# A change to a kernel

A Trainium2 kernel in raw Bass. Each change is traced through the code before it is run; then its result is given, and at the end why.

## The inputs

From the reference program:

~~~python
D_MODEL = 1024
BATCH = 1
SEQ = 128
DEPTH = 1
DEC_BATCH = 1
DEC_SEQ = 256
PAST_LEN = 128
GRID_W = 64
EPS = 1e-6
N_MOD = 6
A_HEADS = 8
A_HEAD_DIM = 64
A_V_DIM = 2 * A_HEAD_DIM
A_QK_W = A_HEADS * 2 * A_HEAD_DIM
A_V_W = A_HEADS * A_V_DIM
Q_BLOCK = 128
ROPE_BASE = 10000.0
S_INNER = 2 * D_MODEL
S_HEADDIM = 64
S_HEADS = S_INNER // S_HEADDIM
S_GROUPS = 4
S_HPG = S_HEADS // S_GROUPS
S_STATE = 128
S_CONV = 3
S_CHUNK = 128
S_CONV_CH = S_INNER + 2 * S_GROUPS * S_STATE
N_EXPERTS = 16
EC_FACTOR = 2
D_FF = 2 * D_MODEL
IN_SIZES = (A_QK_W, A_QK_W, A_V_W, S_INNER, S_CONV_CH, 2 * S_HEADS, 2 * D_MODEL)
IN_SPLIT = tuple(sum(IN_SIZES[:i + 1]) for i in range(len(IN_SIZES) - 1))
IN_WIDTH = sum(IN_SIZES)
kernel_name = 'hybrid_diffattn_ssd_ec_diffusion_step'
~~~

The reference program's inputs, by name, type and shape:

~~~text
x_prompt: float32 [1, 128, 1024]
x_sample: float32 [1, 256, 1024]
cache_k: float32 [1, 1, 128, 8, 128]
cache_v: float32 [1, 1, 128, 8, 128]
state_ssd: float32 [1, 1, 2, 32, 64, 128]
c: float32 [1, 1024]
c_ctx: float32 [1024]
w_ada: float32 [1, 1024, 6144]
b_ada: float32 [1, 6144]
g_pre_mix: float32 [1, 1024]
g_post_mix: float32 [1, 1024]
g_pre_ffn: float32 [1, 1024]
g_post_ffn: float32 [1, 1024]
w_in: float32 [1, 1024, 10304]
lam_q1: float32 [1, 64]
lam_k1: float32 [1, 64]
lam_q2: float32 [1, 64]
lam_k2: float32 [1, 64]
w_subln: float32 [1, 128]
conv_w: float32 [1, 3, 3072]
conv_b: float32 [1, 3072]
dt_bias: float32 [1, 2, 32]
a_log: float32 [1, 2, 32]
d_skip: float32 [1, 32]
w_ssd_norm: float32 [1, 2048]
w_o_attn: float32 [1, 1024, 1024]
w_o_ssd: float32 [1, 2048, 1024]
w_out: float32 [1, 1024, 1024]
w_router: float32 [1, 1024, 16]
w_gate: float32 [1, 16, 1024, 2048]
w_up: float32 [1, 16, 1024, 2048]
w_down: float32 [1, 16, 2048, 1024]
~~~

## The kernel

This version passes the check below. Parts that the changes do not touch are left out, as marked.

~~~python
import math
from contextlib import ExitStack
import numpy as np
import concourse.bass as bass
from concourse import mybir
F32 = mybir.dt.float32
U32 = mybir.dt.uint32
ALU = mybir.AluOpType
ACT = mybir.ActivationFunctionType
AX = mybir.AxisListType
P = 128
NT = 3
NTOK = NT * P
D = 1024
KT = D // P
EPS = 1e-6
CW = 512
A_HEADS, A_HD, A_VD = 8, 64, 128
S_INNER, S_HEADS, S_HD, S_GROUPS, S_STATE = 2048, 32, 64, 4, 128
S_HPG = S_HEADS // S_GROUPS
NE, CAP_P, CAP_S, D_FF = 16, 16, 32, 2048
CAP = CAP_P + CAP_S
HALF = P // 2
GE = 4
# ... lines 25 to 30 left out
FF_SLOTS = 6
C_ID, C_ON, C_TF, C_TB, C_COS, C_SIN, C_IO, C_END = 0, 128, 256, 384, 512, 768, 1024, 1026
HEAD_ORDER = np.arange(P).reshape(2, 2, 2, A_HD // 4).transpose(0, 2, 1, 3).reshape(P)
# ... lines 34 to 54 left out
EC = 12
def by_partition(block):
    return block.reshape(KT, P, -1).transpose(1, 0, 2).reshape(P, -1)
def lay_out_small(inputs):
    def col(name):
        return np.asarray(inputs[name], np.float32).reshape(-1, P).T
    def row(name):
        return np.tile(np.asarray(inputs[name], np.float32).reshape(1, -1), (P, 1))
    vectors = np.concatenate(
        [col(n) for n in ("b_ada", "g_pre_mix", "g_post_mix", "g_pre_ffn", "g_post_ffn", "c_ctx", "c",
                          "conv_w", "conv_b", "w_ssd_norm", "w_subln")]
        + [row(n) for n in ("dt_bias", "a_log", "d_skip")], axis=1)
    lam = np.concatenate([row(n) for n in ("lam_q1", "lam_k1", "lam_q2", "lam_k2")], axis=1)
    x = np.concatenate([np.asarray(inputs["x_prompt"])[0], np.asarray(inputs["x_sample"])[0]])
    x_cm = x.reshape(NTOK, KT, P).transpose(2, 1, 0).reshape(P, KT * NTOK)
    h0 = np.asarray(inputs["state_ssd"])[0, 0].reshape(2, S_GROUPS, S_HPG * S_HD, S_STATE).transpose(0, 1, 3, 2)
    ck = np.asarray(inputs["cache_k"])[0, 0].transpose(2, 1, 0)[HEAD_ORDER]
    return {n: np.ascontiguousarray(a) for n, a in
            (("vectors", vectors), ("lam", lam), ("x_cm", x_cm), ("h0_cm", h0), ("ck_cm", ck))}
def lay_out_weights(inputs):
    mixer = np.empty((len(MIXER_CHUNKS), P, KT * CW), np.float32)
    for n, (_, name, c, k, _) in enumerate(MIXER_CHUNKS):
        block = np.asarray(inputs[name])[0, k * D:(k + 1) * D, c:c + CW]
        if name == "w_in" and c < V0:
            block = block.reshape(D, CW // P, P)[:, :, HEAD_ORDER].reshape(D, CW)
        mixer[n] = by_partition(block)
    gate, up, down = (np.asarray(inputs[n])[0] for n in ("w_gate", "w_up", "w_down"))
    expert = np.empty((NE, EC // 2, P, 2, KT * CW), np.float32)
# ... lines 83 to 92 stand in the diff
                block = (gate, up)[q][e][:, u * CW:(u + 1) * CW]
            elif c < 8:
                block = (gate, up)[u % 2][e][:, u // 2 * D + q * CW:u // 2 * D + (q + 1) * CW]
            elif not e:
                block = down[e][q * D:(q + 1) * D, (u - 4) * CW:(u - 3) * CW]
            else:
                block = down[e][(u - 4) * D:(u - 3) * D, q * CW:(q + 1) * CW]
            expert[e, u, :, q] = by_partition(block)
    dt = by_partition(np.asarray(inputs["w_in"])[0][:, DT0:DT0 + 64])
    return {"mixer_chunks": mixer, "expert_chunks": expert, "dt_columns": np.ascontiguousarray(dt)}
def shape_constants():
    c = np.zeros((P, C_END), np.float32)
    i = np.arange(P)
    c[:, C_ID:C_ID + P] = np.eye(P)
    c[:, C_TF:C_TF + P] = i[:, None] <= i[None, :]
    c[:, C_TB:C_TB + P] = i[:, None] >= i[None, :]
    half, nf = A_HD // 2, A_HD // 4
    c[:, C_ON:C_ON + P] = 1.0
    tok = np.arange(2 * P)
    pos = np.stack([tok // 64, tok % 64]).astype(np.float32)
    inv = np.power(np.float32(10000.0), -np.arange(nf, dtype=np.float32) / np.float32(nf)).astype(np.float32)
    axis = (i % half) // nf
    sign = np.where(i % A_HD < half, -1.0, 1.0)[:, None]
# ... lines 116 to 121 left out
class Count:
    def __init__(self, eng, sem):
        self.eng, self.sem, self.n = eng, sem, 0
    def do(self, ins):
        self.n += 1
        return ins.then_inc(self.sem, 1)
    def settle(self):
        self.eng.wait_ge(self.sem, self.n)
def build(nc, t_in, t_out, consts, scratch):
    ctx = ExitStack()
    with ctx:
        arena = ctx.enter_context(nc.sbuf_tensor("arena", [P, 53184], F32))
        psum = ctx.enter_context(nc.psum_tensor("psum", [P, 8, 512], F32))
        sems = {}
        def sem(name):
            if name not in sems:
                sems[name] = ctx.enter_context(nc.semaphore(name))
            return sems[name]
# ... lines 140 to 149 left out
        slots = [at(16 * s, KT, CW) for s in range(FF_SLOTS)]
        slot_pairs = [at(32 * s, 2, KT * CW) for s in range(FF_SLOTS // 2)]
        cst = at(96, C_END)
        ident, tri_f, tri_b = cst[:, C_ID:C_ID + P], cst[:, C_TF:C_TF + P], cst[:, C_TB:C_TB + P]
# ... lines 154 to 208 left out
        vT = at(162, 4, D)
# ... lines 210 to 220 left out
        x = at(110, NT, D)
        hT = at(122, 16, HALF)
        xe = at(126, KT, HALF)
# ... lines 224 to 233 left out
        y = at(134, NT, D)
# ... lines 235 to 240 left out
        xe0 = at(162, KT, GE, HALF)
        stage_s, stage_p = at(146, D), at(150, D)
        sq_out = at(166, D)
# ... lines 244 to 248 left out
        Gb = at(170, 2, D)
        xeT = at(178, KT, NE - GE, CAP)
        Gt_p, Gt_s = at(196, 4, P), at(198, 4, 2 * P)
        diag = at(203.75, 2, 4, P)
        yg = at(178, NT, D)
        mod_rows = at(89.25, 2, CW)
        weight_slot = {0: slots[0], 1: slots[1], 2: slots[2], 3: slots[3], "a": slots[4], "b": at(134, KT, CW),
                       "c": early_6}
        last_sq = at(32, 2, NT, CW)
        mixer_w, expert_w, dt_cols = t_in["mixer_chunks"], t_in["expert_chunks"], t_in["dt_columns"]
# ... lines 259 to 280 left out
        TILES = (1, 2, 0)
        pieces = [("index", "s"), ("index", "p"), ("turn", 0), ("turn", 1), ("turn", 2)]
        pieces += [("xe_s", k) for k in range(KT)] + [("xe_p", n) for n in range(KT // 2)]
        beside_experts = {(n // 6, n % 6): p for n, p in enumerate(pieces, 4)}
        n_dispatch = len(beside_experts)
        beside_experts.update({(NE - 3 + n // 2, 1 + 3 * (n % 2)): ("gate", n) for n in range(4)})
        piece_no = {p: n for n, (_, p) in enumerate(sorted(beside_experts.items()))}
        def y_sq(t, half):
            n = {0: 44, 1: 28, 2: 30}[t] + half
            return stat[:, n:n + 1]
        FIRST_PAIR = 11
        def place(n):
            if n == 15:
                return "ff_early6", 2, early_6
            s_, count = ((n - 9) % FF_SLOTS, 2) if n < 15 else ((n - 16) % FF_SLOTS, 3)
            return f"ff_slot{s_}", count, slots[s_]
        def pair_place(m):
            return (m - FIRST_PAIR) % (FF_SLOTS // 2), (m - FIRST_PAIR) // (FF_SLOTS // 2) + 1
        def combine_banks(g):
            return (0, 2, 7), (1, 3, 5) if g == NE // GE - 1 else (4, 5, 6)
        def hidden_banks(e, u):
# ... lines 302 to 308 stand in the diff
            n_p, n_x, n_f, n_t = [0], [0], [0], [0]
            x_ring = [4, 4, 0]
            AT["chunk_end"] = {}
            def p_written():
                pe.wait_ge(sem("p_free"), n_p[0])
            def x_written():
                pe.wait_ge(sem("x_free"), n_x[0])
            def p_bank(k=1):
                n = n_p[0]
                n_p[0] += k
                if n + k > 4:
                    pe.wait_ge(sem("p_free"), n + k - 4)
                return psum[:, n % 4] if k == 1 else None
            def p_done(mm):
                mm.then_inc(sem("p_ready"), 1)
            def x_bank():
                n = n_x[0]
                n_x[0] += 1
# ... lines 327 to 329 left out
                return psum[:, first + (n - since) % size]
# ... lines 331 to 365 left out
            def ada(n, b):
                w = chunk("ada", n)
                for k in range(KT):
                    q = k % 4
                    mm = pe.matmul(b[32 * q:32 * q + 32, :], cond[:, k, :], w[:, k, :], start=k < 4, stop=k >= 4,
                                   tile_position=(0, 32 * q))
                return mm
            def ada_cm(j):
                pe.wait_ge(sem(ada_at[j][0]), ada_at[j][1])
                b = x_bank()
                for ct in range(4):
                    row = late_row if j == 11 else mod_rows[:, j % 2]
                    mm = pe.transpose(b[:, ct * P:(ct + 1) * P], row[:, ct * P:(ct + 1) * P], ident)
# ... lines 379 to 386 left out
            def transposes(blocks):
                b = x_bank()
                at_ = 0
                for src in blocks:
                    rows, width = src.shape[0], int(np.prod(src.shape[1:]))
                    mm = pe.transpose(b[0:width, at_:at_ + rows], src, ident[0:rows, 0:rows])
# ... lines 393 to 460 left out
            def side(item):
# ... lines 462 to 466 left out
                elif item[0] == "z":
# ... lines 468 to 526 left out
            for j in range(2):
                n0 = n_p[0]
                p_bank(4)
                for k2 in range(2):
# ... lines 531 to 535 left out
                    for ct in range(4):
                        for k in range(KT):
                            mm = pe.matmul(psum[:, (n0 + ct) % 4, 0:NTOK], w[:, k, ct * P:(ct + 1) * P],
# ... lines 539 to 548 left out
            def fill(kind, n):
# ... lines 550 to 552 left out
                b = psum[:, 4]
# ... lines 554 to 586 left out
            def scores(i):
# ... lines 588 to 594 left out
                for m in range(2):
                    r = slice(m * A_HD, (m + 1) * A_HD)
                    mm = pe.matmul(psum[:, (n + m) % 4, 0:kn], qT[r, h, t * P:(t + 1) * P],
                                   kT[r, h, k0:k0 + kn], start=True, stop=True)
                    p_done(mm)
            def out_of_attn(ct, ks):
                w = chunk("o_attn", ct // 4)
                for k in ks:
                    mm = pe.matmul(psum[:, o_bank[ct], 0:NTOK], w[:, k, ct % 4 * P:(ct % 4 + 1) * P], oTa[:, k, :],
# ... lines 604 to 672 left out
            def x_to_cm(t, j):
                pe.wait_ge(sem("xnew_ready"), 2 * TILES.index(t) + j + 1)
# ... lines 675 to 685 left out
            def mixer_out(t, j, between={}):
                w_o = chunk("out", j)
                n = 2 * TILES.index(t) + j
# ... lines 689 to 698 left out
                if t == TILES[-1]:
# ... lines 700 to 750 left out
            for half in range(2):
                b = p_bank() if half else x_bank()
                for q in range(4):
                    k = 4 * half + q
                    mm = pe.matmul(b[:, q * HALF:(q + 1) * HALF], x[:, 0, k * P:(k + 1) * P], S0_p, start=True, stop=True)
                (p_done if half else x_done)(mm)
# ... lines 757 to 760 left out
            def piece(kind, n):
                number = piece_no[kind, n]
                if number:
                    pe.wait_ge(sem("piece_free"), number)
                b = psum[:, 7]
# ... lines 766 to 769 left out
                elif kind == "turn" and n < 2:
                    for q in range(4):
                        j, t = 2 * n + q // 2, q % 2
                        mm = pe.transpose(b[:, q * P:(q + 1) * P], SG_s[:, t, j * P:(j + 1) * P], ident)
                elif kind == "turn":
                    for j in range(NE // GE):
                        mm = pe.transpose(b[:, j * P:(j + 1) * P],
                                          SG_p[:, GE * j:GE * (j + 1), :].rearrange("p e c -> p (e c)"), ident)
                elif kind == "xe_s":
# ... lines 779 to 781 left out
                elif kind == "xe_p":
                    m_ = (NE - GE) * CAP_P
                    for q in range(2):
                        k = 2 * n + q
                        mm = pe.matmul(b[:, q * m_:(q + 1) * m_], x[:, 0, k * P:(k + 1) * P], S_p, start=True, stop=True)
                else:
                    pe.wait_ge(sem("diag2_ready"), 4 * (n + 1))
                    mm = pe.matmul(b[:, :], ones, diag[:, n % 2].rearrange("p q r -> p (q r)"), start=True, stop=True)
                mm.then_inc(sem("piece_ready"), 1)
            def piece_after(e, u):
                if (e, u) in beside_experts:
                    piece(*beside_experts[e, u])
            def combine(g, half):
                final = g == NE // GE - 1
                pe.wait_ge(sem("stage_written"), 17 + half if final else GE * g + 5)
                if final and half:
                    pe.wait_ge(sem("staged"), 1)
                if not half and not final:
                    pe.wait_ge(sem("piece_free"), n_dispatch)
# ... lines 801 to 811 stand in the diff
                def h_to_cm(j):
                    pe.wait_ge(sem("h_done"), j + 3)
                    pe.wait_ge(sem("hT_done"), j + 1)
                    for a in range(2):
                        mm = pe.transpose(psum[:, 4, a * P:(a + 1) * P], h_sb[:, j % 2, a * P:(a + 1) * P], ident)
                    mm.then_inc(sem("hT_psum"), 1)
                for c in range(EC):
                    if c == 8:
                        h_to_cm(3)
                        pe.wait_ge(sem("hT_done"), 5)
                    if c in (6, 7, 8):
                        pe.wait_ge(sem(f"ff_early{c}"), 16 if c == 6 else 32)
                        w = early_6
                    elif c < 6:
                        pe.wait_ge(sem(f"ff_slot{c}"), 16)
                        w = slots[c]
                    else:
                        name, count, w = place(c)
                        pe.wait_ge(sem(name), 16 * count)
                    if c < 8:
                        j, up = c // 2, c % 2
                        bank, src, k0 = 2 * up + j % 2, x_in, 0
                        if not up:
                            pe.wait_ge(sem("h_done"), j + 1)
                    else:
                        j, up = (c - 8) // 2, c % 2
                        bank, src, k0 = 5 + j, hT, KT * up
                    opens, closes = c < 8 or not up, c < 8 or up
                    for k in range(KT):
# ... lines 841 to 849 left out
                        for q in range(2):
                            mm = pe.matmul(psum[HALF * q:HALF * (q + 1), bank, 0:2 * P], src[:, k0 + k, :],
                                           w_k[:, 2 * P * q:2 * P * (q + 1)], start=bool(opens and k == 0),
                                           stop=bool(closes and k == KT - 1), tile_position=(0, HALF * q))
                    if c < 8:
                        mm.then_inc(sem("gu_ready" if up else "ff_used"), 1)
                        if up and j:
                            h_to_cm(j - 1)
                    else:
                        mm.then_inc(sem(f"d_ready{j}" if up else "ff_used"), 1)
                    if up:
                        piece_after(0, c // 2)
            def unit(m):
                if m >= FIRST_PAIR:
                    p, count = pair_place(m)
                    pe.wait_ge(sem(f"ff_pair{p}"), 16 * count)
                    return slots[2 * p], slots[2 * p + 1]
                for n in (2 * m, 2 * m + 1):
                    name, count, _ = place(n)
                    pe.wait_ge(sem(name), 16 * count)
                return place(2 * m)[2], place(2 * m + 1)[2]
            def into_hidden(e, u, up):
                w = unit(6 * e + 2 * u + up)
                x_in = xe0[:, :, e, :] if e < GE else xe
                for k in range(KT):
                    for q in range(2):
                        mm = pe.matmul(psum[HALF * q:HALF * (q + 1), hidden_banks(e, u)[up], :], x_in[:, k, :], w[q][:, k, :],
                                       start=k == 0, stop=k == KT - 1, tile_position=(0, HALF * q))
                mm.then_inc(sem("up_ready" if up else "gate_ready"), 1)
            def hidden_turned(e, u):
                pe.wait_ge(sem("hid_ready"), 2 * e - 1 + u)
                if e > 1 or u:
                    pe.wait_ge(sem("hid_copied"), 2 * e - 2 + u)
                for n in range(4):
                    mm = pe.transpose(psum[:, turn_bank(e, u), n * P:(n + 1) * P], h_wide[:, n * P:(n + 1) * P], ident)
                mm.then_inc(sem("hid_turned"), 1)
            def out_of_hidden(e, u):
                w = unit(6 * e + 4 + u)
                pe.wait_ge(sem("hid_copied"), 2 * e - 1 + u)
                pe.wait_ge(sem("stage_written"), e + 1)
                for k in range(KT):
                    for q in range(2):
                        mm = pe.matmul(psum[HALF * q:HALF * (q + 1), 5 + e % 2, :], hT[:, KT * u + k, :], w[q][:, k, :],
                                       start=bool(not u and k == 0), stop=bool(u and k == KT - 1), tile_position=(0, HALF * q))
                mm.then_inc(sem("down_ready" if u else "down_half"), 1)
            def last_out(j, part, w, ks):
                for k in ks:
                    for q in range(2):
                        mm = pe.matmul(psum[HALF * q:HALF * (q + 1), 6 - 2 * j, 0:2 * P], hT[:, KT * part + k, :],
# ... lines 899 to 910 stand in the diff
                if e >= GE:
                    pe.wait_ge(sem("xe_ready"), e - GE + 1)
                into_hidden(e, 0, 0)
                if e % GE == 0:
                    combine(e // GE - 1, 0)
                    combine(e // GE - 1, 1)
                piece_after(e, 0)
                into_hidden(e, 0, 1)
                piece_after(e, 1)
                if e % GE == 0:
                    pe.wait_ge(sem("comb_done"), 6 * (e // GE))
                into_hidden(e, 1, 0)
                hidden_turned(e, 0)
                piece_after(e, 2)
                into_hidden(e, 1, 1)
                piece_after(e, 3)
                out_of_hidden(e, 0)
                hidden_turned(e, 1)
# ... lines 929 to 961 stand in the diff
                last_out(1, 1, w[1], range(4, KT)).then_inc(sem("d_ready1"), 1)
                combine(NE // GE - 1, 0)
                combine(NE // GE - 1, 1)
            first_expert()
            for e in range(1, NE - 1):
                expert(e)
            last_expert()
        @block.sync
        def _(sp):
            sp.dma_start(vecs, t_in["vectors"]).then_inc(sem("vec_in"), 16)
            sp.dma_start(x_cm.rearrange("p k n -> p (k n)"), t_in["x_cm"]).then_inc(sem("x_in"), 16)
            def used(*key):
                name, value = AT["chunk_end"][chunk_no[key]]
                sp.wait_ge(sem(name), value)
            for n in range(NM - 1):
                slot, m = chunk_slot[n], last_in_slot[n]
                if slot in (2, 3) and m is None:
                    sp.wait_ge(sem("ssd_over"), 1)
                if m is not None:
                    name, value = AT["chunk_end"][m]
                    sp.wait_ge(sem(name), value)
                sp.dma_start(weight_slot[slot].rearrange("p k n -> p (k n)"), mixer_w[n]).then_inc(sem(f"w_in_slot{slot}"), 16)
                if n == chunk_no["x", 4]:
                    sp.dma_start(lam_in.rearrange("p a d -> p (a d)"), t_in["lam"]).then_inc(sem("lam_in"), 16)
                if n == chunk_no["x", 5]:
                    sp.dma_start(dt_w.rearrange("p k n -> p (k n)"), dt_cols).then_inc(sem("dtw_in"), 16)
                    sp.dma_start(cst[:, C_TF:C_END], consts[:, C_TF:C_END]).then_inc(sem("const_rest"), 16)
            def load(n, s):
                sp.dma_start(slots[s].rearrange("p k n -> p (k n)"), expert_w[n // EC, n % EC // 2, :, n % 2])\
                  .then_inc(sem(f"ff_slot{s}"), 16)
            def load_early(c, dst, k0, n=None):
                n_ = dst.shape[1]
                n = c if n is None else n
                sp.dma_start(dst.rearrange("p k n -> p (k n)"), expert_w[n // EC, n % EC // 2, :, n % 2, k0 * CW:(k0 + n_) * CW])\
                  .then_inc(sem(f"ff_early{c}"), 16)
            def chunk_used_up(c):
                if c >= 8 and c % 2:
                    sp.wait_ge(sem(f"d_ready{(c - 8) // 2}"), 1)
                elif c % 2:
                    sp.wait_ge(sem("gu_ready"), c // 2 + 1)
                else:
# ... lines 1003 to 1009 stand in the diff
            used("o_attn", 0)
            load(0, 0)
            sp.wait_ge(sem("x_ready"), AT["aT_last"])
            load(4, 4)
            used("o_attn", 1)
            load(3, 3)
            sp.wait_ge(sem("attn_over"), 1)
            sp.dma_start(early_6.rearrange("p k n -> p (k n)"), mixer_w[NM - 1]).then_inc(sem("w_in_slotc"), 16)
            load(5, 5)
            load_early(7, early_7a, 0)
            used("out", 0)
            load(2, 2)
            used("out", 1)
            load(1, 1)
            load_early(7, early_7b, 6)
            used("ada", 11)
            load_early(6, early_6, 0)
            sp.wait_ge(sem("yg_ready"), 6)
            load_early(8, early_8a, 0)
            sp.wait_ge(sem("x_free"), AT["routed"])
            load_early(8, early_8b, 4)
            for n in range(9, 15):
                chunk_used_up(n - 9)
                load(n, n - 9)
            chunk_used_up(6)
            load_early(6, early_6, 0, 15)
            for n in range(16, 22):
                if n < 19:
                    chunk_used_up(n - 7)
                else:
                    unit_used_up(6 if n < 21 else 7)
                load(n, n - 16)
# ... lines 1042 to 1049 stand in the diff
                    for h in range(2):
                        sp.dma_start(slots[2 * p + 1][:, 4 * h:4 * h + 4].rearrange("p k n -> p (k n)"),
                                     expert_w[m // 6, m % 6, :, 1, 4 * h * CW:4 * (h + 1) * CW])\
                          .then_inc(sem(f"ff_{'last' if m == 6 * NE - 1 else 'mid'}{h}"), 16)
            for n, t in enumerate(TILES[:2]):
                sp.wait_ge(sem("out_ready"), n + 1)
                sp.dma_start(t_out["xs"][0, (t - 1) * P:t * P, :], x[:, t, :]).then_inc(sem("x_stored"), 16)
            for h in range(2):
                sp.wait_ge(sem("out_ready"), NT + h)
                sp.dma_start(t_out["xp"][0][:, h * CW:(h + 1) * CW], x[:, 0, h * CW:(h + 1) * CW]).then_inc(sem("x_stored"), 16)
            sp.wait_ge(sem("x_stored"), 16 * (NT + 1))
        n_store = [0]
        @block.gpsimd
        def _(pool):
            pool.memset(stat[:, 40:43], -0.5).then_inc(sem("pool_const"), 1)
            pool.wait_ge(sem("pool_const"), 1)
            def power(out, src, waits):
                pool.wait_ge(sem(waits[0]), waits[1])
                pool.tensor_tensor(out, src, stat[:, 40:41], ALU.pow).then_inc(sem("pow_done"), 1)
# ... lines 1069 to 1129 left out
            for t in TILES:
                power(stat[:, 20 + t:21 + t], stat[:, 24 + t:25 + t], ("ms2_ready", TILES.index(t) + 1))
                power(stat[:, t:t + 1], stat[:, 4 + t:5 + t], ("ms3_ready", TILES.index(t) + 1))
            pool.wait_ge(sem("x_ready"), AT["routed"])
            pool.memset(xe0[:, :, :, CAP:HALF], 0.0).then_inc(sem("pads_zero"), 1)
            pool.memset(xe[:, :, CAP:HALF], 0.0).then_inc(sem("pads_zero"), 1)
            pool.memset(SG_p[:, :, CAP_P:CAP_S], 0.0).then_inc(sem("pads_zero"), 1)
            for n, t in enumerate(TILES):
# ... lines 1138 to 1140 left out
        def _(act):
            n_p, n_t, n_c = [0], [0], [0]
            use_of_conv = []
            def p_take():
# ... lines 1145 to 1147 left out
                return psum[:, n % 4]
# ... lines 1149 to 1194 left out
            def items(todo):
                prev = None
                for it in [*todo, None]:
# ... lines 1198 to 1202 left out
                    elif it and it[0] == "z":
                        nxt = (z_tanh, it[1], it[2], z_in(it[1], it[2]))
                    elif it:
# ... lines 1206 to 1272 left out
            def filled(kind, n):
                n_f[0] += 1
                act.wait_ge(sem("f_ready"), n_f[0])
                b = psum[:, 4]
# ... lines 1277 to 1289 left out
                elif kind == "ga":
# ... lines 1291 to 1325 left out
            def y_square(t, j):
                if t != TILES[0]:
                    act.wait_ge(sem("p_free"), n_p[0] - 1)
                b = p_take()
                p_free(act.activation(ysq_out[:, j, :], b[:, :], ACT.Square, scale=D ** -0.5, accum_out=y_sq(t, j)))
            def x_square(t):
                m = TILES.index(t)
# ... lines 1333 to 1335 left out
                act.activation(sq_out, x[:, t, :], ACT.Square, scale=D ** -0.5, accum_out=stat[:, 32 + t:33 + t])\
                   .then_inc(sem("xsq_ready"), 1)
            def l_exp(t):
                act.wait_ge(sem("lgm_ready"), TILES.index(t) + 1)
# ... lines 1340 to 1354 left out
            def to_experts(half, cnd, o, cap):
                b = p_take()
                n_ = GE * cap
                for q in range(4):
                    k = 4 * half + q
# ... lines 1360 to 1367 left out
            def diagonals(n):
                if n >= 2:
                    act.wait_ge(sem("piece_ready"), piece_no["gate", n - 2] + 1)
                cnd, j = n // 2, n % 2
                for q in range(4):
                    act.activation(diag[:, n % 2, q, :], ident, ACT.Copy,
                                   scale=gpost[:, KT + 4 * j + q, cnd:cnd + 1]).then_inc(sem("diag2_ready"), 1)
            def staged(e, bank, width, c0, qs=(0, 1)):
                i = e % GE
                for q in qs:
                    for dst, lo in ((stage_s, 0), (stage_p, CAP_S)):
                        cp = act.activation(dst[CAP_S * i:CAP_S * (i + 1), c0 + q * width:c0 + (q + 1) * width],
                                            psum[HALF * q + lo:HALF * q + lo + CAP_S, bank, 0:width], ACT.Copy)
                cp.then_inc(sem("stage_written"), 1)
            for j in range(4):
                act.wait_ge(sem("gu_ready"), j + 1)
                act.wait_ge(sem("h_done"), j + 1)
                act.activation(sg[:, j % 2, :], psum[:, j % 2, 0:2 * P], ACT.Silu).then_inc(sem("sg_ready"), 1)
# ... lines 1386 to 1388 left out
            act.wait_ge(sem("h_done"), 6)
            for e in range(1, NE):
                if e == NE - 3:
                    diagonals(0)
                    diagonals(1)
                for u in range(2):
                    act.wait_ge(sem("gate_ready"), 2 * e - 1 + u)
                    if e > 1 or u:
                        act.wait_ge(sem("hid_ready"), 2 * e - 2 + u)
                    act.activation(sg_wide, psum[:, hidden_banks(e, u)[0], :], ACT.Silu).then_inc(sem("sg_wide_ready"), 1)
                    if e == NE - 2:
                        diagonals(2 + u)
                if e < NE - 1:
                    act.wait_ge(sem("down_ready"), e)
                    staged(e, 5 + e % 2, CW, 0)
            done = 6 * (NE // GE - 1)
            for j in range(2):
                act.wait_ge(sem(f"d_ready{j}"), 2)
# ... lines 1407 to 1418 stand in the diff
        def _(dve):
            c = Count(dve, sem("dve_step"))
            n_x, n_t, n_c = [0], [0], [0]
            x_ring = [4, 4, 0]
            z_at = {}
            def x_take():
                n = n_x[0]
                n_x[0] += 1
                dve.wait_ge(sem("x_ready"), n + 1)
                first, size, since = x_ring
                return psum[:, first + (n - since) % size]
            def x_free(ins):
                return ins.then_inc(sem("x_free"), 1)
            def link(ins):
                c.do(ins)
                c.settle()
            def x_settle():
                dve.wait_ge(sem("x_free"), n_x[0])
# ... lines 1437 to 1452 left out
            x_free(dve.tensor_scalar(stat[:, 4:7], b[:, 0:3], 1.0 / D, EPS, ALU.mult, ALU.add))
# ... lines 1454 to 1457 left out
            for t in range(NT):
                dve.tensor_scalar(rdiag[:, t, :], ident, stat[:, t:t + 1], None, ALU.mult).then_inc(sem("rdiag_ready"), 1)
# ... lines 1460 to 1475 left out
            for half in range(2):
                ada_cm(2 * half)
                ada_cm(2 * half + 1)
                affine(aff1, 8, 0, 48, 4 * half, 4).then_inc(sem("aff1_ready"), 1)
                dve.wait_ge(sem("aff1_ready"), half + 1)
                for k in range(4 * half, 4 * half + 4):
                    if not half:
# ... lines 1483 to 1512 left out
            def items(todo):
                prev = None
                for it in [*todo, None]:
# ... lines 1516 to 1521 left out
                    elif it and it[0] == "z":
# ... lines 1523 to 1681 left out
            def rope(kind, h):
# ... lines 1683 to 1686 left out
                c.do(dve.tensor_tensor(dst, rope_raw[:, i % 2, :], cos_t, ALU.mult))
                c.do(dve.tensor_tensor(rope_tmp, rope_partner[:, i % 2, :], sin_t, ALU.mult))
# ... lines 1689 to 1693 left out
            def row_maxima(i):
# ... lines 1695 to 1697 left out
                link(dve.tensor_reduce(row_max[:, i % 2, :], psum[:, b0:b0 + 2, 0:keys(i)], AX.X, ALU.max))
                dve.tensor_scalar(neg_max[:, i % 2, :], row_max[:, i % 2, :], -(A_HD ** -0.5), None, ALU.mult)\
                   .then_inc(sem("nmax_ready"), 1)
            def mix(j):
# ... lines 1702 to 1704 left out
                c.do(dve.tensor_tensor(inv_sum[:, j % 2, 1:2], inv_sum[:, j % 2, 1:2], lam_t[:, 4:5], ALU.mult))
# ... lines 1706 to 1749 left out
            for cnd in range(2):
                c.do(dve.tensor_tensor(wr_scaled[:, cnd], wr, wide(aff2[:, 0:KT, cnd], NE), ALU.mult))
                c.do(dve.tensor_tensor(wr_shift[:, cnd], wr, wide(aff2[:, KT:2 * KT, cnd], NE), ALU.mult))
            c.settle()
            dve.tensor_reduce(wr_bias, wr_shift.rearrange("p c k e -> p c e k"), AX.X, ALU.add).then_inc(sem("wr_bias_ready"), 1)
            def diagonals(n):
                for q in range(4):
                    dve.tensor_scalar(diag[:, n % 2, q, :], ident, gpost[:, 4 * (n % 2) + q, n // 2:n // 2 + 1],
# ... lines 1758 to 1766 left out
            for half in range(2):
                for i in range(4 * half, 4 * half + 4):
                    merge(i)
                for n in (2 * half, 2 * half + 1):
                    b = x_take()
                    x_free(dve.tensor_copy(Gb[:, n // 2, (n % 2) * CW:(n % 2 + 1) * CW], b[:, :]))
                    if not half:
# ... lines 1774 to 1780 left out
            def gated(t, j):
                n = 2 * TILES.index(t) + j
                at_ = AT["w_out"][n]
                dve.wait_ge(sem("p_free"), at_)
                cols_ = slice(j * CW, (j + 1) * CW)
                dve.tensor_tensor(y[:, t, cols_], psum[:, (at_ - 1) % 4], Gb[:, min(t, 1), cols_], ALU.mult)\
                   .then_inc(sem("yg_ready"), 1)
            def y_mean(t):
                m = TILES.index(t)
# ... lines 1790 to 1792 left out
            def x_new(t):
                m = TILES.index(t)
                dve.wait_ge(sem("pow_done"), pw[0] + 2 * m + 1)
                dve.wait_ge(sem("yg_ready"), 2 * m + 2)
                for j in range(2):
                    cols_ = slice(j * CW, (j + 1) * CW)
                    dve.scalar_tensor_tensor(x[:, t, cols_], y[:, t, cols_], stat[:, 20 + t:21 + t], x[:, t, cols_],
                                             ALU.mult, ALU.add).then_inc(sem("xnew_ready"), 1)
            def x_mean(t):
                dve.wait_ge(sem("xsq_ready"), TILES.index(t) + 1)
# ... lines 1803 to 1806 left out
            def logits(t):
                dve.wait_ge(sem("pow_done"), pw[0] + 2 * TILES.index(t) + 2)
# ... lines 1809 to 1813 left out
            def affinity(t):
                dve.wait_ge(sem("lge_ready"), TILES.index(t) + 1)
# ... lines 1816 to 1824 left out
            def columns(dst, experts, o, cap):
                iv = idx_f[0:NE, o:o + cap].unsqueeze(1).broadcast_to([NE, experts, cap])
                dve.tensor_tensor(dst[0:NE, :].rearrange("p (e c) -> p e c", c=cap), iv,
                                  wide(ident[0:NE, 0:experts], cap), ALU.mult).then_inc(sem("idx_ready"), 1)
# ... lines 1829 to 1882 left out
            for k in range(4):
                last = dve.tensor_scalar(xe0[:, k, :, CAP_S:CAP], b[:, k * HALF:(k + 1) * HALF].rearrange("p (e c) -> p e c", c=CAP_P),
# ... lines 1885 to 1895 left out
            def piece(kind, n):
                number = piece_no[kind, n]
                dve.wait_ge(sem("piece_ready"), number + 1)
                b = psum[:, 7]
# ... lines 1900 to 1907 left out
                elif kind == "index":
# ... lines 1909 to 1912 left out
                elif kind == "turn" and n < 2:
                    last = dve.tensor_copy(Gt_s[:, 2 * n:2 * n + 2, :].rearrange("p j t -> p (j t)"), b[:, :])
                elif kind == "turn":
                    last = dve.tensor_copy(Gt_p.rearrange("p j t -> p (j t)"), b[:, :])
                elif kind == "xe_s":
                    last = dve.tensor_scalar(xeT[:, n, :, 0:CAP_S], b[:, 0:(NE - GE) * CAP_S].rearrange("p (e c) -> p e c", c=CAP_S),
                                             aff2[:, n, 1:2], aff2[:, KT + n, 1:2], ALU.mult, ALU.add)
                elif kind == "xe_p":
# ... lines 1921 to 1925 left out
                else:
                    last = dve.tensor_copy(Gb[:, n // 2, (n % 2) * CW:(n % 2 + 1) * CW], b[:, :])
                last.then_inc(sem("piece_free"), 1)
# ... lines 1929 to 1931 left out
            def combined(g, half):
                for n, t in enumerate(TILES):
                    dve.wait_ge(sem("comb_ready"), 6 * g + 3 * half + n + 1)
                    acc = y[:, t, half * CW:(half + 1) * CW]
                    bank = psum[:, combine_banks(g)[half][n], :]
                    if g == 0:
                        dve.tensor_copy(acc, bank).then_inc(sem("comb_done"), 1)
                    else:
                        dve.tensor_tensor(acc, acc, bank, ALU.add).then_inc(sem("comb_done"), 1)
            def first_hidden_to_cm(j):
                dve.wait_ge(sem("hT_psum"), j + 1)
                dve.tensor_copy(hT[:, 4 * j:4 * j + 4, :].rearrange("p (q a) s -> p a q s", a=2),
                                psum[:, 4, 0:2 * P].rearrange("p (a q s) -> p a q s", a=2, q=2)).then_inc(sem("hT_done"), 1)
            for j in range(4):
                dve.wait_ge(sem("sg_ready"), j + 1)
                dve.tensor_tensor(h_sb[:, j % 2, :], sg[:, j % 2, :], psum[:, 2 + j % 2, 0:2 * P], ALU.mult)\
# ... lines 1948 to 1954 left out
            def hidden(e, u):
                dve.wait_ge(sem("sg_wide_ready"), 2 * e - 1 + u)
                dve.wait_ge(sem("up_ready"), 2 * e - 1 + u)
                dve.tensor_tensor(h_wide, sg_wide, psum[:, hidden_banks(e, u)[1], :], ALU.mult)\
                   .then_inc(sem("hid_ready"), 1)
            def hidden_to_cm(e, u):
                dve.wait_ge(sem("hid_turned"), 2 * e - 1 + u)
                dve.tensor_copy(hT[:, KT * u:KT * (u + 1), :].rearrange("p (q n) s -> p n q s", q=2),
                                psum[:, turn_bank(e, u), :].rearrange("p (n q s) -> p n q s", n=4, q=2))\
                   .then_inc(sem("hid_copied"), 1)
            for e in range(1, NE):
                if e % GE == 0:
                    combined(e // GE - 1, 0)
                    combined(e // GE - 1, 1)
                piece_after(e, 0)
                hidden(e, 0)
                piece_after(e, 1)
                hidden_to_cm(e, 0)
                piece_after(e, 2)
                hidden(e, 1)
                if e == GE - 1:
                    dve.wait_ge(sem("piece_free"), n_dispatch)
                if GE - 1 <= e < NE - 1:
                    dve.tensor_copy(xe[:, :, 0:CAP], xeT[:, :, e + 1 - GE, :]).then_inc(sem("xe_ready"), 1)
                piece_after(e, 3)
                hidden_to_cm(e, 1)
                piece_after(e, 4)
                piece_after(e, 5)
            done = 6 * (NE // GE - 1)
# ... lines 1984 to 1991 stand in the diff
                dve.scalar_tensor_tensor(x[:, t, cols_], yg[:, t, cols_], stat[:, 20 + t:21 + t], x[:, t, cols_], ALU.mult, ALU.add)\
                   .then_inc(sem("out_ready"), 1)
            dve.wait_ge(sem("d_ready1"), 2)
            i, q = GE - 1, 1
            for dst, lo in ((stage_s, 0), (stage_p, CAP_S)):
                last = dve.tensor_copy(dst[CAP_S * i:CAP_S * (i + 1), CW + q * 2 * P:CW + (q + 1) * 2 * P],
# ... lines 1998 to 2018 stand in the diff
            c.settle()
            for h in range(2):
                normed(2, slice(h * CW, (h + 1) * CW))
    return nc
def kernel(**inputs):
    import numpy as _np
    import concourse.bacc as _bacc
    from concourse import mybir as _mybir
    from concourse.bass_utils import run_bass_kernel_spmd as _run
    names = ["x_prompt", "x_sample", "cache_v", "w_router"]
    nc = _bacc.Bacc("TRN2", target_bir_lowering=False, num_devices=1)
    arrays, t_in, t_out = {}, {}, {}
    f32 = _mybir.dt.float32
    given = {name: _np.ascontiguousarray(inputs[name]) for name in names}
    given.update(lay_out_weights(inputs))
    given.update(lay_out_small(inputs))
    for name, a in given.items():
        arrays["in_" + name] = a
        t_in[name] = nc.dram_tensor("in_" + name, a.shape, f32, kind="ExternalInput").ap()
    arrays["shape_consts"] = shape_constants()
    consts = nc.dram_tensor("shape_consts", (P, C_END), f32, kind="ExternalInput").ap()
    outs = {"xp": (1, P, D), "xs": (1, 2 * P, D), "k": (2 * A_HD, A_HEADS, P),
# ... lines 2041 to 2048 left out
    got["state"] = _np.ascontiguousarray(got["state"].transpose(0, 1, 3, 2)).reshape(1, 1, 2, S_HEADS, S_HD, S_STATE)
    return tuple(got[name] for name in outs)
~~~

## The check

Each version is built for the chip and then run in the instruction-level simulator with its race detector on. The run must end, and the outputs must be finite and agree with the reference within bounds. A version can fail by a data race, a semaphore race, a deadlock, NaN or inf, wrong values, a read of memory that it has not written, or a refusal by the build. The simulator fills memory that was never written with NaN and refuses most reads of bytes that still belong to an earlier tile. The race detector takes semaphore waits and drains, with what follows from them, as order. Queue order serves between TensorE's matmuls and transposes, except in the row-tile case below; on another engine it does not order a compute instruction's write after an earlier compute instruction's read, whatever the distance. It also counts as data races, when nothing orders them, two engines on one PSUM bank and 32-partition quadrant, reads included; two matmuls from different row tiles of one tiling mode into one bank and quadrant; and two Pool instructions in which different Q7 cores both read or both write the same 16 partitions, the cores being counted from each operand's start partition. A wait on an engine's compute instruction covers its earlier compute instructions. Most reads of SBUF or PSUM bytes last written under another tensor's name are refused, padding included.

## Change 1, to the kernel above

~~~diff
--- before.py
+++ after.py
@@ -83,10 +83,10 @@
     for e in range(NE):
         for c in range(EC):
             u, q = divmod(c, 2)
-            if e == NE - 1 and u == 4:
-                expert[e, u, :, q] = by_partition(up[e][:, D:D_FF]).reshape(P, 2, -1)[:, q]
+            if e == NE - 1 and u in (3, 4):
+                expert[e, u, :, q] = by_partition((gate, up)[u - 3][e][:, D:D_FF]).reshape(P, 2, -1)[:, q]
                 continue
-            if e == NE - 1 and u == 3:
+            if e == NE - 1 and u == 2:
                 expert[e, u, :, q] = by_partition(down[e][0:D, q * CW:(q + 1) * CW])
                 continue
             if c < 8 and not e:
@@ -302,7 +302,6 @@
             return (1, 3) if e == NE - 1 else (1 - u, 3 - u)
         def turn_bank(e, u):
             return 1 if e == NE - 1 and u else 4
-        summed_in_psum = ((0, 0), (0, 1), (0, 2), (1, 2))
         block = ctx.enter_context(nc.Block())
         @block.tensor
         def _(pe):
@@ -801,11 +800,10 @@
                 for n, t in enumerate(TILES):
                     bank = combine_banks(g)[half][n]
                     cols_ = slice(half * CW, (half + 1) * CW)
-                    opens = not (final and (half, n) in summed_in_psum)
                     if t:
-                        mm = pe.matmul(psum[:, bank, :], Gt_s[:, g, (t - 1) * P:t * P], stage_s[:, cols_], start=opens, stop=True)
+                        mm = pe.matmul(psum[:, bank, :], Gt_s[:, g, (t - 1) * P:t * P], stage_s[:, cols_], start=not final, stop=True)
                     else:
-                        mm = pe.matmul(psum[:, bank, :], Gt_p[:, g, :], stage_p[:, cols_], start=opens, stop=True)
+                        mm = pe.matmul(psum[:, bank, :], Gt_p[:, g, :], stage_p[:, cols_], start=not final, stop=True)
                     mm.then_inc(sem("comb_ready"), 1)
             def first_expert():
                 x_in = xe0[:, :, 0, :]
@@ -899,12 +897,9 @@
                                        w[:, k, 2 * P * q:2 * P * (q + 1)], start=bool(not part and k == 0),
                                        stop=bool(part and k == KT - 1), tile_position=(0, HALF * q))
                 return mm
-            def sum_so_far():
-                pe.wait_ge(sem("piece_free"), len(piece_no))
-                pe.wait_ge(sem("stage_written"), NE)
-                for half, n in summed_in_psum:
-                    pe.matmul(psum[:, combine_banks(NE // GE - 1)[half][n], :], ident,
-                              y[:, TILES[n], half * CW:(half + 1) * CW], start=True, stop=False)
+            def sum_so_far(half, n):
+                pe.matmul(psum[:, combine_banks(NE // GE - 1)[half][n], :], ident,
+                          y[:, TILES[n], half * CW:(half + 1) * CW], start=True, stop=False)
             def expert(e):
                 if e > 1:
                     pe.wait_ge(sem("hid_ready"), 2 * e - 2)
@@ -929,33 +924,44 @@
                 piece_after(e, 4)
                 out_of_hidden(e, 1)
                 piece_after(e, 5)
+            def into_last_hidden(up):
+                e = NE - 1
+                w = unit(6 * e + 3 + up)
+                for k in range(KT):
+                    if not up and k == 4:
+                        pe.wait_ge(sem("ff_half"), 16)
+                    if up and k in (4, 6):
+                        pe.wait_ge(sem(f"ff_mid{k // 2 - 2}"), 16)
+                    for q in range(2):
+                        mm = pe.matmul(psum[HALF * q:HALF * (q + 1), hidden_banks(e, 1)[up], :], xe[:, k, :],
+                                       w[k // 4][:, 2 * (k % 4) + q, :], start=k == 0, stop=k == KT - 1,
+                                       tile_position=(0, HALF * q))
+                mm.then_inc(sem("up_ready" if up else "gate_ready"), 1)
             def last_expert():
                 e = NE - 1
                 pe.wait_ge(sem("hid_ready"), 2 * e - 2)
                 pe.wait_ge(sem("xe_ready"), e - GE + 1)
                 into_hidden(e, 0, 0)
+                pe.wait_ge(sem("piece_free"), len(piece_no))
+                sum_so_far(0, 0)
+                sum_so_far(0, 1)
                 into_hidden(e, 0, 1)
-                pe.wait_ge(sem("sg_wide_ready"), 2 * e - 1)
-                into_hidden(e, 1, 0)
                 hidden_turned(e, 0)
-                sum_so_far()
-                w = unit(6 * e + 3)
+                sum_so_far(0, 2)
+                pe.wait_ge(sem("stage_written"), NE)
+                sum_so_far(1, 2)
+                w = unit(6 * e + 2)
                 pe.wait_ge(sem("hid_copied"), 2 * e - 1)
-                for j in range(2):
-                    last_out(j, 0, w[j], range(KT))
-                w = unit(6 * e + 4)
-                for k in range(KT):
-                    if k in (4, 6):
-                        pe.wait_ge(sem(f"ff_mid{k // 2 - 2}"), 16)
-                    for q in range(2):
-                        mm = pe.matmul(psum[HALF * q:HALF * (q + 1), hidden_banks(e, 1)[1], :], xe[:, k, :],
-                                       w[k // 4][:, 2 * (k % 4) + q, :], start=k == 0, stop=k == KT - 1,
-                                       tile_position=(0, HALF * q))
-                mm.then_inc(sem("up_ready"), 1)
+                last_out(0, 0, w[0], range(KT))
+                last_out(1, 0, w[1], range(KT)).then_inc(sem("down_half"), 1)
+                into_last_hidden(0)
+                into_last_hidden(1)
                 hidden_turned(e, 1)
+                sum_so_far(1, 1)
                 w = unit(6 * e + 5)
                 pe.wait_ge(sem("hid_copied"), 2 * e)
                 last_out(0, 1, w[0], range(KT)).then_inc(sem("d_ready0"), 1)
+                sum_so_far(1, 0)
                 pe.wait_ge(sem("ff_last0"), 16)
                 last_out(1, 1, w[1], range(4))
                 pe.wait_ge(sem("ff_last1"), 16)
@@ -1003,7 +1009,9 @@
                     sp.wait_ge(sem("ff_used"), c // 2 + 1)
             def unit_used_up(m):
                 e, u = divmod(m, 6)
-                if u < 4:
+                if e == NE - 1 and u == 2:
+                    sp.wait_ge(sem("down_half"), e)
+                elif u < 4:
                     sp.wait_ge(sem("up_ready" if u % 2 else "gate_ready"), 2 * e - 1 + u // 2)
                 else:
                     sp.wait_ge(sem("down_ready" if u == 5 else "down_half"), e)
@@ -1042,8 +1050,12 @@
             for m in range(FIRST_PAIR, 6 * NE):
                 p, _ = pair_place(m)
                 unit_used_up(m - 3)
-                if m < 6 * NE - 2:
+                if m < 6 * NE - 3:
                     sp.dma_start(slot_pairs[p], expert_w[m // 6, m % 6]).then_inc(sem(f"ff_pair{p}"), 16)
+                elif m == 6 * NE - 3:
+                    for h, name in ((0, f"ff_pair{p}"), (1, "ff_half")):
+                        sp.dma_start(slots[2 * p + h].rearrange("p k n -> p (k n)"), expert_w[m // 6, m % 6, :, h])\
+                          .then_inc(sem(name), 16)
                 else:
                     sp.dma_start(slots[2 * p].rearrange("p k n -> p (k n)"), expert_w[m // 6, m % 6, :, 0])\
                       .then_inc(sem(f"ff_pair{p}"), 16)
@@ -1407,12 +1419,8 @@
                 staged(NE - 1, 6 - 2 * j, 2 * P, j * CW, (0,) if j else (0, 1))
             for j in range(2):
                 for n, t in enumerate(TILES):
-                    if (j, n) in summed_in_psum:
-                        act.wait_ge(sem("comb_ready"), done + 3 * j + n + 1)
-                        of = psum[:, combine_banks(NE // GE - 1)[j][n], :]
-                    else:
-                        act.wait_ge(sem("comb_done"), done + n + 1)
-                        of = y[:, t, j * CW:(j + 1) * CW]
+                    act.wait_ge(sem("comb_ready"), done + 3 * j + n + 1)
+                    of = psum[:, combine_banks(NE // GE - 1)[j][n], :]
                     act.activation(last_sq[:, j, t, :], of, ACT.Square, scale=D ** -0.5,
                                    accum_out=y_sq(t, j)).then_inc(sem("last_sq_ready"), 1)
         @block.vector
@@ -1984,8 +1992,8 @@
             last_banks = combine_banks(NE // GE - 1)
             def times_gate(n, half):
                 t, cols_ = TILES[n], slice(half * CW, (half + 1) * CW)
-                of = psum[:, last_banks[half][n], :] if (half, n) in summed_in_psum else y[:, t, cols_]
-                c.do(dve.tensor_tensor(yg[:, t, cols_], of, Gb[:, min(t, 1), cols_], ALU.mult))
+                dve.wait_ge(sem("comb_ready"), done + 3 * half + n + 1)
+                c.do(dve.tensor_tensor(yg[:, t, cols_], psum[:, last_banks[half][n], :], Gb[:, min(t, 1), cols_], ALU.mult))
             def normed(n, cols_):
                 t = TILES[n]
                 dve.wait_ge(sem("pow_done"), pw[0] + n + 1)
@@ -1998,21 +2006,12 @@
                                        psum[HALF * q + lo:HALF * q + lo + CAP_S, 4, 0:2 * P])
             last.then_inc(sem("staged"), 1)
             for n in range(NT):
-                dve.wait_ge(sem("last_sq_ready"), n + 1)
                 times_gate(n, 0)
-            for n in range(2):
-                dve.wait_ge(sem("comb_ready"), done + NT + n + 1)
-                acc = y[:, TILES[n], CW:D]
-                dve.tensor_tensor(acc, acc, psum[:, last_banks[1][n], :], ALU.add).then_inc(sem("comb_done"), 1)
             for n, t in enumerate(TILES):
-                if n < 2:
-                    dve.wait_ge(sem("comb_done"), done + n + 1)
-                    times_gate(n, 1)
+                times_gate(n, 1)
                 dve.wait_ge(sem("last_sq_ready"), NT + n + 1)
                 dve.tensor_scalar(stat[:, 24 + t:25 + t], y_sq(t, 0), EPS, y_sq(t, 1), ALU.add, ALU.add)\
                    .then_inc(sem("ms4_ready"), 1)
-                if n == 2:
-                    times_gate(n, 1)
                 if n:
                     c.settle()
                     normed(n - 1, slice(0, D))
~~~

### Trace

**Step 1. Hunks.**
1. Layout, last expert: pair 2 becomes `down[e][0:D]`, pair 3 gate columns `D:D_FF`, pair 4 up columns `D:D_FF`.
2. `summed_in_psum` removed.
3. `combine`: `start=not final` on all six final banks.
4. `sum_so_far(half, n)`: one identity matmul, its two waits moved out.
5. New `into_last_hidden`; `last_expert` reordered; new `ff_half` wait, new `down_half` increment; `sg_wide_ready` wait removed.
6. `unit_used_up`: `down_half` for e = 15, u = 2.
7. Pair m = 93 loaded as two DMAs (`ff_pair{p}`, `ff_half`).
8. ScalarE squares all six final banks from PSUM after `comb_ready`.
9. `times_gate` always reads PSUM and waits `comb_ready`.
10. VectorE tail: `last_sq_ready` wait before `times_gate(n, 0)` removed, adds into `y` removed, `times_gate(2, 1)` moved ahead of its `last_sq_ready` wait.

**Step 2. Banks.** NE // GE − 1 = 3, `done` = 18. Final banks: half 0 is (0, 2, 7), half 1 is (1, 3, 5). For e = 15 hidden banks are gate 1, up 3 for both u. `turn_bank(15, 0)` = 4, `turn_bank(15, 1)` = 1. `last_out` writes bank 6 (j = 0) and bank 4 (j = 1), columns 0:256.

**Step 3. Weight loads.** Units of e = 15 are m = 90 to 95. `pair_place(93)`: 82 % 3 = 1, count 82 // 3 + 1 = 28. `ff_pair1` gets one increment of 16 per m = 12, 15, …, 93, which is 28 DMAs, so the wait for 448 is met by the h = 0 DMA into `slots[2]`. `slots[3]` comes with `ff_half`, waited at k == 4, the first k with `k // 4` = 1.

Is the indexing right? `by_partition` of a 1024 × 1024 block gives 8192 elements per partition as (k, 1024). Half q holds k = 4q to 4q+3. As a slot [8, 512], row `2 * (k % 4) + q` is column half q of row-block k. This matches `w[k // 4][:, 2 * (k % 4) + q, :]`.

m = 92 goes as one pair DMA (92 < 93), p = 0, and holds down rows 0:D with q as column half, which `last_out(j, 0, w[j])` expects. m = 94 takes `ff_mid0/1`, m = 95 takes `ff_last0/1`.

**Step 4. Slot release.** Load 93 waits `gate_ready` ≥ 29, load 94 `up_ready` ≥ 29; both come from `into_hidden(15, 0, ·)`, which need only units 90 and 91. Load 95 (83+1 = 84, p = 0) overwrites `slots[0]`, `slots[1]` and waits `down_half` ≥ 15. Experts 1 to 14 give 14 increments, and the new one on the last matmul of `last_out(1, 0)` gives 15. The Trainium skill, "TensorE: Matmul & The Clock Gate", states that matmuls start and end in program order, so both readers of unit 92 are done. No cycle: that matmul needs unit 92, `hid_copied` 29 and the waits ahead of them on TensorE, and none of these needs load 95.

**Step 5. Early `sum_so_far`.** `(0,0)` and `(0,1)` write banks 0 and 2 and read `y`. Banks 0 and 2 were hidden banks of (14, 1), covered by `hid_ready` ≥ 28. `y` was last written by `combined(2, ·)` at e = 12 on VectorE, before the instruction that gives `hid_ready` 28. `(0,2)` writes bank 7 after `piece_free` ≥ `len(piece_no)`. `(1,2)` writes bank 5 after `stage_written` ≥ 16. `out_of_hidden` waits e + 1 for the staging of e − 1, so staging of e brings the count to e + 2. Bank 5 was last staged for e = 13 (15) and bank 6 for e = 14 (16). Both are free.

**Step 6. Removed `sg_wide_ready` wait.** `into_last_hidden(0)` rewrites bank 1, read by the Silu of (15, 0). `hidden_turned(15, 0)` comes earlier and waits `hid_ready` ≥ 29, whose instruction waited `sg_wide_ready` ≥ 29. Banks 1 and 3 are both released by that. Bank 4 is rewritten by `last_out(1, 0)` after `hid_copied` ≥ 29.

**Step 7. Late `sum_so_far`.** `(1,1)` writes bank 3 after `hidden_turned(15, 1)` waited `hid_ready` ≥ 30, the last read of bank 3. `(1,0)` writes bank 1 after `hid_copied` ≥ 30, the copy out of turn bank 1. Each opens with `start=True` over all 128 partitions and 512 columns. No later `start=True` lands on banks 0, 2, 7, 1, 3 or 5 before the final `combine`, so `start=False` accumulates on the seeded sums. Values are right in all six banks.

**Step 8. Readers of the final banks, half 0.** `comb_ready` reaches 19, 20, 21 for banks 0, 2, 7, then 22, 23, 24 for banks 1, 3, 5.

ScalarE, j = 0, n = 0: `act.wait_ge(sem("comb_ready"), done + 3 * j + n + 1)` = 19, then Square reads `psum[:, 0, :]`.

VectorE, n = 0: `dve.wait_ge(sem("comb_ready"), done + 3 * half + n + 1)` = 19, then `tensor_tensor` reads `psum[:, 0, :]`.

Does anything order the two reads? In the passing code `dve.wait_ge(sem("last_sq_ready"), n + 1)` put VectorE behind the Square; hunk 10 removes it. The earlier VectorE waits in the tail are `d_ready1` ≥ 2 and `comb_ready`, both from TensorE. The latest ScalarE work that `comb_ready` 19 follows is `stage_written` ≥ 17, which precedes the Squares. In the other direction, ScalarE's Square loop waits on `comb_ready` alone; `dve_step` is waited only by VectorE. The `staged` increment reaches TensorE for half 1 and precedes `times_gate(0, 0)`, so it carries no order for that read.

Both engines read bank 0, all four quadrants, released by the same value 19. The Trainium skill, "PSUM — Partial Sum Buffer", states that a ScalarE read with a VectorE read on one bank and quadrant raises a collision. The check counts this as a data race, reads included. The same holds for bank 2 at 20 and bank 7 at 21.

**Step 9. Half 1.** `times_gate(0, 1)` waits `comb_ready` ≥ 22 and reads bank 1; `last_sq_ready` ≥ 4 is waited only after it. ScalarE reads bank 1 at 22 as well. For n = 1, VectorE has seen `last_sq_ready` 4, but the Square of bank 3 is number 5. For n = 2 it has seen 5, and bank 5 is number 6. These are three more unordered pairs.

**Step 10. Remaining points.** `times_gate` has one PSUM input and one SBUF input, legal for VectorE. `y_sq(t, 0)` and `y_sq(t, 1)` are read after `last_sq_ready` ≥ NT + n + 1, which covers both. `normed(n - 1)` follows `c.settle()`. The removed `comb_done` increments 19 and 20 have no printed waiter left; TensorE's highest wait is 18 at e = 12. The Pool waits at lines 1138 to 1140 are left out.

**Step 11. Weighing.** Layout, loads, semaphore counts and the seeded accumulation close in steps 3 to 7, and no cycle appears. The first fault is the pair of unordered reads of bank 0 by ScalarE and VectorE after `comb_ready` 19. No wait links them on any schedule, and five more pairs follow. The run should be stopped by the race detector as a PSUM bank conflict.

Verdict before the run: it fails with a data race (chance of passing: 3 in 100).

### Result

The version failed with a data race.

~~~text
PsumBankConflict: PSUM bank conflict (core 0): Activation READ(psum) and the earlier DVE READ(psum) both use PSUM bank 0, partitions 0-31, and nothing orders them: the earlier instruction is DVE instruction #1089 and engine Activation is only synchronized with DVE instructions through #1086.
Prior Instruction I-8326 : DVE TensorTensor wait:S[comb_ready]>=19 out=[dt.float32@arena_set+46592:[[53184, 128], [1, 512]]] in=[dt.float32@psum_set:[[4096, 128], [1, 512]], dt.float32@arena_set+44544:[[53184, 128], [1, 512]]] op=AluOpType.mult  update:S[dve_step]++1
Current Instruction I-6292 : ACT Activation wait:S[comb_ready]>=19 out=[dt.float32@arena_set+8704:[[53184, 128], [1, 512]], dt.float32@arena_set+27797:[[53184, 128], [1, 1]]] in=[dt.float32@psum_set:[[4096, 128], [1, 512]], 0, 0.03125, 0] func=ActivationFunctionType.Square  update:S[last_sq_ready]++1
~~~

## Why change 1 failed

Another version passed the same check. Against the failing version:

~~~diff
--- before.py
+++ after.py
@@ -1992,7 +1992,7 @@
             last_banks = combine_banks(NE // GE - 1)
             def times_gate(n, half):
                 t, cols_ = TILES[n], slice(half * CW, (half + 1) * CW)
-                dve.wait_ge(sem("comb_ready"), done + 3 * half + n + 1)
+                dve.wait_ge(sem("last_sq_ready"), 3 * half + n + 1)
                 c.do(dve.tensor_tensor(yg[:, t, cols_], psum[:, last_banks[half][n], :], Gb[:, min(t, 1), cols_], ALU.mult))
             def normed(n, cols_):
                 t = TILES[n]
@@ -2008,10 +2008,10 @@
             for n in range(NT):
                 times_gate(n, 0)
             for n, t in enumerate(TILES):
-                times_gate(n, 1)
                 dve.wait_ge(sem("last_sq_ready"), NT + n + 1)
                 dve.tensor_scalar(stat[:, 24 + t:25 + t], y_sq(t, 0), EPS, y_sq(t, 1), ALU.add, ALU.add)\
                    .then_inc(sem("ms4_ready"), 1)
+                times_gate(n, 1)
                 if n:
                     c.settle()
                     normed(n - 1, slice(0, D))
~~~

The change makes ScalarE's Square and VectorE's `times_gate` both read all six final banks in PSUM, where the passing kernel had them share four, bank 0 included, and it drops `dve.wait_ge(sem("last_sq_ready"), n + 1)`, which in the passing kernel held VectorE's read of bank 0 behind the Square.

With `done` = 6 × 3 = 18, half 0 and n = 0, both engines wait for `comb_ready` ≥ 19 and read `combine_banks(3)[0][0]`, bank 0. The message names this pair: I-8326 (TensorTensor) and I-6292 (Square), each with `comb_ready>=19`. ScalarE is ordered after VectorE only through #1086, and the read is #1089.

The deciding rule is in the Trainium skill, "PSUM — Partial Sum Buffer": two engines on one bank and quadrant at once collide, read against read included. The message applies the same rule.

The passing version makes `times_gate` wait for `last_sq_ready` ≥ `3 * half + n + 1`. Squares are issued in that order, so values 1 to 6 belong to banks 0, 2, 7, 1, 3, 5. Each Square waited on `comb_ready`, so TensorE's write is covered too. This cures all six pairs, including the half 1 pairs the trace named.

By that page a chip is harmed too: overlapping reads raise `PSUM_COLLISION` and mostly return wrong data (not run on a chip).

The trace in hindsight. Step 8 decided it: both reads of bank 0 released by `comb_ready` 19, the pair in the message. One statement of step 5 is false: by `staged(e, 5 + e % 2, CW, 0)` bank 6 was last staged for e = 13 (15) and bank 5 for e = 14 (16), the reverse of what it says. The wait for 16 covers both, so its conclusion that both are free stands.

Step 5's count for `stage_written` (staging of e gives e + 2) was inferred from TensorE's waits, since expert 0's staging lines are left out. Step 10 left the Pool waits open for the same reason. The passing version keeps the layout, loads and seeding unchanged, so its simulator run supports the conclusions of steps 3 to 7 and shows those waits are met. The five further pairs of steps 8 and 9 are not reported by the message (not run separately); the new wait in `times_gate` orders them.

To carry over. When a change moves a ScalarE read and a VectorE read onto the same PSUM bank and 32-partition quadrant, check that something orders one after the other's completion, such as a wait on its semaphore for that bank; a shared wait on the matmul's semaphore releases both together.
